# A change to a kernel

A Trainium2 kernel in Tile. Each change is traced through the code before it is run; then its result is given, and at the end why.

## The inputs

From the reference program:

~~~python
D_MODEL = 1024
BATCH = 1
SEQ = 1024
DEPTH = 2
DEC_BATCH = 8
DEC_SEQ = 1
PAST_LEN = 8192
PAGE_SIZE = 128
H_RET = 4
RET_DK = 128
RET_DV = 128
RET_W = H_RET * RET_DV
RET_CHUNK = 128
GM_GROUPS = 4
GM_CH = 128
GM_W = GM_GROUPS * GM_CH
GMLP_CHUNK = 128
MIX_W = RET_W + GM_W
IN_W = 4 * RET_W + 2 * GM_W
D_FF = 2048
CONV_W = 3
ROPE_BASE = 10000.0
EPS = 1e-6
kernel_name = "hybrid_retention_gmlp_convffn_step"
_drawn_inputs = setup_inputs
def setup_inputs(seed: int = 0) -> dict:
    key = jax.random.key(seed)
    ks = jax.random.split(key, 24)
    def nrm(k, shape, s):
        return jax.random.normal(k, shape, jnp.float32) * s
    D = D_MODEL
    return {
        "x_prompt": nrm(ks[0], (BATCH, SEQ, D), 1.0),
        "x_sample": nrm(ks[1], (DEC_BATCH, DEC_SEQ, D), 1.0),
        "state_ret": nrm(ks[2], (DEPTH, DEC_BATCH, H_RET, RET_DK, RET_DV), 0.5),
        "state_conv": nrm(ks[3], (DEPTH, DEC_BATCH, CONV_W - 1, 2 * D_FF), 1.0),
        "c_prompt": nrm(ks[4], (BATCH, D), 1.0),
        "c_sample": nrm(ks[5], (DEC_BATCH, D), 1.0),
        "w_ada": nrm(ks[6], (DEPTH, D, 6 * D), D ** -0.5),
        "b_ada": nrm(ks[7], (DEPTH, 6 * D), 0.01),
        "g_mix": 1.0 + nrm(ks[8], (DEPTH, D), 0.01),
        "w_in": nrm(ks[9], (DEPTH, D, IN_W), D ** -0.5),
        "ret_gn_gain": 1.0 + nrm(ks[10], (DEPTH, RET_W), 0.01),
        "gmlp_ln_gain": 1.0 + nrm(ks[11], (DEPTH, GM_W), 0.01),
        "w_s": nrm(ks[12], (DEPTH, GM_GROUPS, GMLP_CHUNK, GMLP_CHUNK), GMLP_CHUNK ** -0.5),
        "b_s": 1.0 + nrm(ks[13], (DEPTH, GM_GROUPS, GMLP_CHUNK), 0.1),
        "w_out": nrm(ks[14], (DEPTH, MIX_W, D), MIX_W ** -0.5),
        "g_ffn": 1.0 + nrm(ks[15], (DEPTH, D), 0.01),
        "w_up": nrm(ks[16], (DEPTH, D, 2 * D_FF), D ** -0.5),
        "conv_w": nrm(ks[17], (DEPTH, CONV_W, 2 * D_FF), CONV_W ** -0.5),
        "conv_b": nrm(ks[18], (DEPTH, 2 * D_FF), 0.01),
        "w_down": nrm(ks[19], (DEPTH, D_FF, D), D_FF ** -0.5),
        "g_final": 1.0 + nrm(ks[20], (D,), 0.01),
    }
def setup_inputs(seed=0):
    import zlib
    import numpy as np
    out = dict(_drawn_inputs(seed))
    spreads = {}
    factors = {'g_mix': 5.33,
     'ret_gn_gain': 8.0,
     'gmlp_ln_gain': 5.633,
     'g_ffn': 5.493,
     'conv_b': 7.856,
     'g_final': 5.91}
    for name, (base, spread) in spreads.items():
        noise = np.random.default_rng([zlib.crc32(name.encode()), seed]).standard_normal(out[name].shape)
        drawn = base * np.exp(spread * noise) if base else spread * noise
        out[name] = __import__('jax').numpy.asarray(drawn.astype(out[name].dtype))
    for name, factor in factors.items():
        out[name] = (out[name] * factor).astype(out[name].dtype)
    return out
~~~

## The kernel

This version passes the check below. Parts that the changes do not touch are left out, as marked.

~~~python
from contextlib import ExitStack
import concourse.bass as bass
import concourse.tile as tile
from concourse import mybir
from concourse._compat import with_exitstack
F32 = mybir.dt.float32
F32R = mybir.dt.float32r
I32 = mybir.dt.int32
ACTF = mybir.ActivationFunctionType
ALU = mybir.AluOpType
AX = mybir.AxisListType
DEPTH = 2
D = 1024
SEQ = 1024
NB = 8
T = SEQ + NB
CW = 344
NC3 = 3
KT = 8
DFF = 2048
# ... lines 21 to 31 stand in the diff
        self.ready, self.done = 0, False
class Side:
    def __init__(self):
        self.q, self.now = [], 0
    def add(self, gen, after=(), prio=1):
        t = Task(gen, tuple(after), prio)
        i = 0
        while i < len(self.q) and self.q[i].prio <= prio:
# ... lines 40 to 65 stand in the diff
    nc = tc.nc
    cp = ctx.enter_context(tc.tile_pool(name="const", bufs=1))
    lp = ctx.enter_context(tc.tile_pool(name="layer", bufs=1))
    tp = ctx.enter_context(tc.tile_pool(name="slots", bufs=NSLOT))
    sp = ctx.enter_context(tc.tile_pool(name="small", bufs=2))
    pb = ctx.enter_context(tc.tile_pool(name="pbig", bufs=2, space=bass.MemoryType.PSUM))
    pq = ctx.enter_context(tc.tile_pool(name="pside", bufs=2, space=bass.MemoryType.PSUM))
    side = Side()
    count = [0]
    def slot(name, dt=F32):
        count[0] += 1
        return tp.tile([128, SLOT], dt, tag="t", name=f"{name}_{count[0]}")
    def big():
        count[0] += 1
        return pb.tile([128, NC3, 512], F32, tag="big", name=f"big_{count[0]}")
    def sps():
        count[0] += 1
# ... lines 83 to 89 stand in the diff
    ones_m = cp.tile([128, 32], F32, name="ones_m")
    eye8 = cp.tile([8, 8], F32, name="eye8")
    eyeb = cp.tile([128, 8, 8], F32, name="eyeb")
    masks = cp.tile([128, 4, 128], F32, name="masks")
    dec = cp.tile([128, 16], F32, name="dec")
    pars = cp.tile([128, DEPTH, NPAR], F32, name="pars")
    gf = cp.tile([128, 8], F32, name="gf")
    X = cp.tile([128, KT, T], F32, name="X")
    XS = cp.tile([128, KT, NB], F32, name="XS")
    ACS = cp.tile([128, KT, NB], F32, name="ACS")
# ... lines 100 to 153 stand in the diff
        nc.tensor.matmul(out, whi, rlo, start=False, stop=False)
        nc.tensor.matmul(out, wlo, rhi, start=False, stop=stop)
    def block(ps, whi, wlo, rhi, rlo, start, stop):
        for c in range(NC3):
            s = slice(c * CW, (c + 1) * CW)
            nc.tensor.matmul(ps[:, c, 0:CW], whi, rhi[:, s], start=start, stop=False)
        for c in range(NC3):
            s = slice(c * CW, (c + 1) * CW)
            nc.tensor.matmul(ps[:, c, 0:CW], whi, rlo[:, s], start=False, stop=False)
        for c in range(NC3):
# ... lines 164 to 216 stand in the diff
            out=y.bitcast(I32), in0=x.bitcast(I32), scalar1=-0.5, scalar2=float(0x5F1FFFF9),
            op0=ALU.mult, op1=ALU.add)
        tt(out=t, in0=y, in1=y, op=ALU.mult)
        stt(out=t, in0=t, scalar=-0.703952253, in1=x, op0=ALU.mult, op1=ALU.mult)
        stt(out=y, in0=t, scalar=0.703952253 * 2.38924456, in1=y, op0=ALU.add, op1=ALU.mult)
        tt(out=t, in0=y, in1=y, op=ALU.mult)
        tt(out=t, in0=t, in1=x, op=ALU.mult)
        stt(out=t, in0=t, scalar=-10.0 / 3.0, in1=t, op0=ALU.add, op1=ALU.mult)
# ... lines 225 to 239 stand in the diff
                nc.gpsimd.tensor_tensor(out=g, in0=ACS, in1=gate[:, :, 1:9], op=ALU.mult)
# ... lines 241 to 316 stand in the diff
                        out=xs, in0=ps[:, j, 0:n], scalar=gt[:, m, 0:1], in1=xs, op0=ALU.mult, op1=ALU.add)
                if c == 2:
                    sl = slice(ms[0], ms[-1] + 1)
# ... lines 320 to 326 stand in the diff
            self.l, self.mod, self.raw, self.i = l, mod, {}, 0
        def issue(self, upto):
            while self.i < min(upto, 48):
                t = slot("ada")
                nc.sync.dma_start(out=t[:, 0:1024], in_=w_ada[self.l, self.i // 8, self.i % 8])
                self.raw[self.i] = t
                self.i += 1
        def part(self, p, ahead):
            mod = self.mod
            ps = sps()
            for k in range(KT):
                i = p * 8 + k
                self.issue(min(i + ahead, (p + 1) * 8))
                w = self.raw.pop(i)
                for j in range(4):
                    nc.tensor.matmul(
                        ps[32 * j:32 * j + 32, 0:256], scond[:, k, :], w[:, j * 256:(j + 1) * 256],
                        start=(k == 0), stop=(k == KT - 1), tile_position=(0, 32 * j))
                yield
            t = small([128, 256], "adat")
            nc.scalar.activation(out=t, in_=ps[:, 0:256], func=ACTF.Copy)
            yield 2
            ps = sps()
            for n in range(2):
                nc.tensor.transpose(ps[:, n * 128:(n + 1) * 128], t[:, n * 128:(n + 1) * 128], ident)
            src = ps[:, 0:256].rearrange("p (n j b) -> p j n b", n=2, j=4)[:, :, :, 0:9]
            bias = pars[:, self.l, P_ADA + p * 8:P_ADA + (p + 1) * 8].rearrange("p (j n) -> p j n", n=2)
            nc.vector.tensor_tensor(
                out=mod[:, p].rearrange("p (j n) b -> p j n b", n=2), in0=src,
                in1=bias.unsqueeze(3).to_broadcast([128, 4, 2, 9]), op=ALU.add)
            if p in (1, 4):
                g0 = P_GMIX if p == 1 else P_GFFN
                gb = pars[:, self.l, g0:g0 + 8].unsqueeze(2).to_broadcast([128, 8, 9])
                nc.vector.scalar_tensor_tensor(
                    out=mod[:, p], in0=mod[:, p], scalar=1.0, in1=gb, op0=ALU.add, op1=ALU.mult)
    mods = [cp.tile([128, 6, 8, 9], F32, name=f"mod{l}") for l in range(DEPTH)]
    adas = [Ada(l, mods[l]) for l in range(DEPTH)]
    def col(l, c):
        return pars[:, l, c:c + 1]
    def halves(src, dst, evac):
        for hf in range(2):
            ps = sps()
            for q in range(4):
                t0 = (hf * 4 + q) * 128
# ... lines 371 to 373 left out
    def split_act(mix):
        hi, lo = slot("ahi", F32R), slot("alo", F32R)
# ... lines 376 to 378 left out
    class Head:
        def __init__(self, l, h, cos, sin):
            self.l, self.h, self.cos, self.sin = l, h, cos, sin
            self.tasks = []
# ... lines 383 to 404 left out
        def evacs(self):
            return [self.evac_v, self.evac_k, self.evac_q, self.evac_g]
# ... lines 407 to 422 left out
        def task_k(self):
            h = self.h
            kt = slot("kt")
            yield 4
            def ev(hf, ps):
                nc.scalar.activation(
                    out=kt[:, hf * 512:(hf + 1) * 512], in_=ps, func=ACTF.Identity, scale=dec[:, h:h + 1])
# ... lines 430 to 436 stand in the diff
            S = self.S[:, 0:1024].rearrange("p (c e) -> p c e", c=8)
            for hf in range(2):
                ps = sps()
                for q in range(4):
                    t = slice((hf * 4 + q) * 128, (hf * 4 + q + 1) * 128)
# ... lines 442 to 487 left out
        def task_q(self):
# ... lines 489 to 494 left out
            for hf in range(2):
                ps = sps()
                for q in range(4):
                    t = slice((hf * 4 + q) * 128, (hf * 4 + q + 1) * 128)
                    nc.tensor.matmul(ps[:, q * 128:(q + 1) * 128], self.k[:, t], self.q[:, t], start=True, stop=True)
                nc.vector.tensor_tensor(
                    out=at[:, hf * 512:(hf + 1) * 512].rearrange("p (c i) -> p c i", c=4),
                    in0=ps.rearrange("p (c i) -> p c i", c=4),
# ... lines 503 to 509 stand in the diff
                    c = hf * 4 + q
                    t = slice(c * 128, (c + 1) * 128)
# ... lines 512 to 524 left out
        def task_o(self):
            l, h = self.l, self.h
            mix = slot("mix")
            gain = col(l, P_GN + h)
            yield 2
            def ev(hf, ps):
                s = slice(hf * 512, (hf + 1) * 512)
                nc.vector.scalar_tensor_tensor(
                    out=mix[:, s], in0=ps, scalar=gain, in1=self.g[:, s], op0=ALU.mult, op1=ALU.mult)
            yield from halves(self.o, mix, ev)
            ps = sps()
            nc.tensor.transpose(ps[:, 0:8], self.os, ident[0:8, 0:8])
            nc.vector.scalar_tensor_tensor(
# ... lines 538 to 545 stand in the diff
            nc.scalar.activation(out=v3(self.vv), in_=ps[:, :, 0:CW], func=ACTF.Gelu_apprx_tanh)
            self.tasks.append(side.add(self.task_v()))
        def evac_u(self, ps):
            self.u = slot("u")
            nc.scalar.activation(out=v3(self.u), in_=ps[:, :, 0:CW], func=ACTF.Gelu_apprx_tanh)
            self.tasks.append(side.add(self.task_s(), after=self.tasks))
        def evacs(self):
            return [self.evac_vv, self.evac_u]
# ... lines 554 to 570 left out
        def task_v(self):
            l, g = self.l, self.g
            self.vn = slot("vn")
            yield 2
            def ev(hf, ps):
                self.layer_norm(ps, 128, 4, self.vn[:, hf * 512:(hf + 1) * 512])
# ... lines 577 to 592 stand in the diff
            mix, tmp = slot("mix"), slot("tmp")
            yield 2
            for hf in range(2):
                ps = sps()
# ... lines 597 to 609 left out
    class Ffn:
        def __init__(self, l, cbs, acol):
            self.l, self.cbs, self.acol = l, cbs, acol
            self.f, self.tasks = {}, {}
        def get(self, *ps):
            side.drain(*[self.tasks[p] for p in ps])
            return [tuple(t[:, 0:T] for t in self.f.pop(p)) for p in ps]
# ... lines 617 to 633 left out
        def evac_b(self, ps, p):
            c1, c2 = self.c1, self.conv(ps, 16 + p)
            def rest():
                yield 2
                nc.vector.tensor_tensor(out=c2[:, 0:T], in0=c2[:, 0:T], in1=c1[:, 0:T], op=ALU.mult)
                hi, lo = slot("ahi", F32R), slot("alo", F32R)
                nc.scalar.activation(out=hi[:, 0:T], in_=c2[:, 0:T], func=ACTF.Copy)
                yield 2
                nc.vector.tensor_tensor(
                    out=lo[:, 0:T], in0=c2[:, 0:T], in1=hi.bitcast(F32)[:, 0:T], op=ALU.subtract)
                self.f[p] = (hi, lo)
            self.tasks[p] = side.add(rest())
        def evacs(self, p):
# ... lines 647 to 653 stand in the diff
        nc.gpsimd.dma_start(out=dec, in_=cdec)
        nc.gpsimd.dma_start(out=eye8, in_=eye8_d)
        nc.gpsimd.dma_start(out=eyeb, in_=eyeb_d)
        nc.gpsimd.dma_start(out=gf, in_=gfin)
        nc.gpsimd.dma_start(out=XS, in_=xT[:, :, SEQ:T])
        nc.vector.memset(ones_m, RS / D)
        nc.scalar.activation(out=scond, in_=craw, func=ACTF.Silu)
# ... lines 661 to 710 stand in the diff
            if l == 0:
                for p in range(2, 6):
                    ada_t[p] = side.add(adas[0].part(p, 3), after=list(ada_t.values())[-1:], prio=2)
# ... lines 714 to 749 stand in the diff
                if p == 0:
                    joint(ffn.evacs(0), norms)
                    if l + 1 < DEPTH:
                        for q in range(6):
# ... lines 754 to 770 stand in the diff
    import concourse.bacc as _bacc
    import concourse.tile as _tile
    from concourse import mybir as _mybir
    from concourse.bass_utils import run_bass_kernel_spmd as _run
    a = {k: np.asarray(v) for k, v in inputs.items()}
    f32 = np.float32
    L = DEPTH
    def feat(x):
        return np.moveaxis(x.reshape(x.shape[:-1] + (-1, 128)), -1, -2)
    x_all = np.concatenate([a["x_prompt"][0], a["x_sample"][:, 0]], 0)
    xT = x_all.T.reshape(8, 128, T).transpose(1, 0, 2)
    c_all = np.concatenate([a["c_prompt"], a["c_sample"], np.zeros((23, D), f32)], 0)
    cT = c_all.T.reshape(8, 128, 32).transpose(1, 0, 2)
# ... lines 784 to 792 stand in the diff
    wsT = a["w_s"].transpose(0, 3, 1, 2)
    par = np.concatenate([
        feat(a["g_mix"]), feat(a["g_ffn"]), feat(a["ret_gn_gain"]), feat(a["gmlp_ln_gain"]),
# ... lines 796 to 802 stand in the diff
    rope = np.stack([np.concatenate([cos, cos], 0), np.concatenate([-sin, sin], 0)])
    i = np.arange(128, dtype=np.float64)
    g = np.array(GAMMA, np.float64)
# ... lines 806 to 808 left out
    cdec = np.concatenate([s * g[None, :] ** (127.0 - i[:, None]), qd, RS * qd * qd, np.zeros((128, 4))], 1)
    ident = np.eye(128)
# ... lines 811 to 825 stand in the diff
    for name, v in ins.items():
        v = np.ascontiguousarray(v)
        arrays[f"in_{name}"] = v
        args.append(nc.dram_tensor(f"in_{name}", v.shape, _mybir.dt.from_np(v.dtype), kind="ExternalInput").ap())
    for name, shape in outs.items():
        args.append(nc.dram_tensor(f"out_{name}", shape, F32, kind="ExternalOutput").ap())
# ... lines 832 to 838 left out
    return (
        np.ascontiguousarray(y[None, :SEQ]),
        np.ascontiguousarray(y[SEQ:, None]),
        np.ascontiguousarray(o["rp"][:, None]),
# ... lines 843 to 847 stand in the diff
~~~

## The check

Each version is built for the chip and then run in the instruction-level simulator with its race detector on. The run must end, and the outputs must be finite and agree with the reference within bounds. A version can fail by a data race, a semaphore race, a deadlock, NaN or inf, wrong values, a read of memory that it has not written, or a refusal by the build. The simulator fills memory that was never written with NaN and refuses most reads of bytes that still belong to an earlier tile. Tile gives a tile its slot at its first write; tiles of one tag take their slots in the order in which the code first writes them, while other ready work may be reordered; a deadlock over slots is found when the kernel is built.

## Change 1, to the kernel above

~~~diff
--- before.py
+++ after.py
@@ -21,11 +21,18 @@
 EPS = 1e-6
 PAST = 8192
 SLOT = T + 2
-NSLOT = 20
+NSLOT = 21
 QW = CW // 4
 RS = 64.0 / 9.0
 GAMMA = [1.0 - 2.0 ** (-5.0 - h) for h in range(4)]
 P_GMIX, P_GFFN, P_GN, P_LN, P_CW, P_CB, P_ADA, P_W00, P_B0, NPAR = 0, 8, 16, 20, 24, 120, 152, 200, 204, 208
+OUT_GROUPS = ((0, 1, 4), (5, 2), (3, 6, 7))
+DOWN_GROUPS = ((0, 1), (2, 3), (4, 5), (6, 7), (8, 9), (10, 11, 12), (13, 14, 15))
+DOWN_AFTER = {2: 0, 4: 1, 6: 2, 8: 3, 10: 4, 15: 5}
+GROUPS3 = ((0, 1, 2), (3, 4, 5), (6, 7))
+POOL_LO = (0, 2, 3, 5, 6)
+RAW = 2
+KB = 1.31
 class Task:
     def __init__(self, gen, after, prio):
         self.gen, self.after, self.prio = gen, after, prio
@@ -40,26 +47,23 @@
             i += 1
         self.q.insert(i, t)
         return t
-    def tick(self, n=1):
-        for _ in range(n):
-            self.now += 1
-            for t in self.q:
-                if t.ready <= self.now and all(a.done for a in t.after):
-                    self._step(t)
-                    break
-    def _step(self, t):
-        try:
-            t.ready = self.now + (next(t.gen) or 1)
-        except StopIteration:
-            t.done = True
-            self.q.remove(t)
+    def tick(self, us):
+        self.now += us
+        for t in self.q:
+            if t.ready <= self.now and all(a.done for a in t.after):
+                try:
+                    t.ready = self.now + (next(t.gen) or 1.0)
+                except StopIteration:
+                    t.done = True
+                    self.q.remove(t)
+                break
     def drain(self, *tasks):
         while not all(t.done for t in tasks):
-            self.tick()
+            self.tick(0.5)
 @with_exitstack
 def tile_hybrid_decoder_step(
     ctx: ExitStack, tc: tile.TileContext,
-    xT, cT, w_in, w_out, w_up, w_down, w_ada, s_ret, s_conv, wsT, bs, lng, par, gfin,
+    xT, cT, w_in, w_out, w_up, w_down, w_ada, s_ret, s_conv, wsT, bs, par, gfin,
     rope, cmask, cdec, ident_d, eye8_d, eyeb_d,
     yT, acol_o, ncs0_o, rp_o, rs_o, vr_o,
 ):
@@ -83,7 +87,7 @@
         return pq.tile([128, 512], F32, tag="side", name=f"side_{count[0]}")
     def small(shape, name, bufs=2):
         count[0] += 1
-        return sp.tile(shape, F32, tag=name, name=f"{name}_{count[0]}", bufs=bufs)
+        return sp.tile(shape, F32, tag=name, name=f"{name}_{count[0]}", bufs=3 if name == "tok" else bufs)
     def v3(t, off=0):
         return t[:, off:off + T].rearrange("p (c n) -> p c n", c=NC3)
     ident = cp.tile([128, 128], F32, name="ident")
@@ -100,54 +104,82 @@
     Hh = cp.tile([128, KT, T], F32R, name="Hh")
     Hl = cp.tile([128, KT, T], F32R, name="Hl")
     Hhf = Hh.bitcast(F32)
+    vrows = cp.tile([128, DEPTH, 4, NB], F32, name="vrows")
     craw = slot("craw")[:, 0:256].rearrange("p (k b) -> p k b", k=KT)
     scond = cp.tile([128, KT, 32], F32, name="scond")
-    pieces = []
+    pieces, units = [], []
     for l in range(DEPTH):
-        def wi(m):
-            pieces.append(w_in[l, m])
-        def wo(k):
-            pieces.extend([w_out[l, k, 0], w_out[l, k, 1]])
+        def add(*aps):
+            pieces.extend(aps)
+            units.append(len(aps))
         def head(h):
-            for m in (8 + h, 4 + h, h, 12 + h):
-                wi(m)
+            return [w_in[l, m] for m in (8 + h, 4 + h, h, 12 + h)]
         def group(g):
-            wi(20 + g)
-            wi(16 + g)
-        head(0), head(1), group(0), wo(0), group(1), head(2), wo(2), head(3), group(2), group(3), wo(1), wo(3)
+            return [w_in[l, 20 + g], w_in[l, 16 + g]]
+        def rows(w, groups):
+            o = 0
+            for g in groups:
+                yield [w[l, o + i] for i in range(len(g))]
+                o += len(g)
+        out, down = list(rows(w_out, OUT_GROUPS)), list(rows(w_down, DOWN_GROUPS))
+        h0 = head(0)
+        add(*h0[0:2])
+        for p in h0[2:] + head(1) + group(0) + group(1):
+            add(p)
+        add(*out[0])
+        for p in head(2) + head(3) + group(2) + group(3):
+            add(p)
+        add(*out[1])
+        add(*out[2])
         for p in range(16):
-            pieces.extend([w_up[l, p], w_up[l, 16 + p]])
-            if p >= 2 and p % 2 == 0 and p < 14:
-                pieces.extend([w_down[l, p // 2 - 1, 0], w_down[l, p // 2 - 1, 1]])
-        pieces.extend([w_down[l, 6, 0], w_down[l, 6, 1], w_down[l, 7, 0], w_down[l, 7, 1]])
+            if p == 0:
+                add(w_up[l, 0], w_up[l, 16])
+            else:
+                add(w_up[l, p])
+                add(w_up[l, 16 + p])
+            if p in DOWN_AFTER:
+                add(*down[DOWN_AFTER[p]])
+        add(*down[-1])
     class Weights:
         def __init__(self):
-            self.raw, self.split, self.n = {}, {}, 0
-            self.issued = self.done = 0
+            self.raw, self.split = {}, {}
+            self.issued = self.done = self.n = self.unit = 0
         def issue(self, upto):
             while self.issued < min(upto, len(pieces)):
                 t = slot("raw")
                 nc.sync.dma_start(out=t[:, 0:1024], in_=pieces[self.issued])
                 self.raw[self.issued] = t
                 self.issued += 1
-        def prepare(self, upto):
-            while self.done < min(upto, len(pieces)):
-                self.issue(self.done + 1)
-                r = self.raw.pop(self.done)
-                hi, lo = slot("whi", F32R), slot("wlo", F32R)
-                nc.scalar.activation(out=hi[:, 0:1024], in_=r[:, 0:1024], func=ACTF.Copy)
-                nc.vector.tensor_tensor(
-                    out=lo[:, 0:1024], in0=r[:, 0:1024], in1=hi.bitcast(F32)[:, 0:1024], op=ALU.subtract)
-                self.split[self.done] = (hi, lo)
-                self.done += 1
-        def get(self):
-            self.prepare(self.n + 1)
-            w = self.split.pop(self.n)
-            self.n += 1
-            self.issue(self.n + 3)
-            return w
-        def ahead(self, n=1):
-            self.prepare(self.n + n)
+        def prepare(self):
+            i = self.done
+            self.issue(i + 1)
+            r = self.raw.pop(i)
+            hi, lo = slot("whi", F32R), slot("wlo", F32R)
+            nc.scalar.activation(out=hi[:, 0:1024], in_=r[:, 0:1024], func=ACTF.Copy)
+            nc.vector.tensor_tensor(
+                out=lo[:, 0:1024], in0=r[:, 0:1024], in1=hi.bitcast(F32)[:, 0:1024], op=ALU.subtract)
+            self.split[i] = (hi, lo)
+            self.done += 1
+            self.issue(self.done + RAW)
+        def ahead(self, keep=0):
+            if self.unit < len(units) and self.done < self.n + units[self.unit] - keep:
+                self.prepare()
+        def get(self, lazy=0):
+            k = units[self.unit]
+            while self.done < self.n + k - lazy:
+                self.prepare()
+            r = range(self.n, self.n + k)
+            self.n += k
+            self.unit += 1
+            return r
+        def __getitem__(self, i):
+            while self.done <= i:
+                self.prepare()
+            return self.split[i]
+        def tile(self, unit, t):
+            hi, lo = self[unit[t // 8]]
+            c = (t % 8) * 128
+            return hi[:, c:c + 128], lo[:, c:c + 128]
     W = Weights()
     def mm3(out, whi, wlo, rhi, rlo, start, stop):
         nc.tensor.matmul(out, whi, rhi, start=start, stop=False)
@@ -164,53 +196,54 @@
             s = slice(c * CW, (c + 1) * CW)
             nc.tensor.matmul(ps[:, c, 0:CW], wlo, rhi[:, s], start=False, stop=stop)
     def unit(evac):
-        hi, lo = W.get()
+        u = W.get()
         ps = big()
         for k in range(KT):
-            ks = slice(k * 128, (k + 1) * 128)
-            block(ps, hi[:, ks], lo[:, ks], Hh[:, k], Hl[:, k], k == 0, k == KT - 1)
-            if k == 4:
+            hi, lo = W.tile(u, k)
+            block(ps, hi, lo, Hh[:, k], Hl[:, k], k == 0, k == KT - 1)
+            if k in (2, 4, 6):
                 W.ahead()
             if k < KT - 1:
-                side.tick()
+                side.tick(KB)
         evac(ps)
-        side.tick()
+        side.tick(KB)
     def joint(evacs, norms):
-        ws = [W.get(), W.get()]
+        u = W.get()
         pss = [big(), big()]
         for c in range(NC3):
             side.drain(norms[c])
             s = slice(c * CW, (c + 1) * CW)
-            for (hi, lo), ps in zip(ws, pss):
+            for i, ps in enumerate(pss):
                 for k in range(KT):
-                    ks = slice(k * 128, (k + 1) * 128)
-                    mm3(ps[:, c, 0:CW], hi[:, ks], lo[:, ks], Hh[:, k, s], Hl[:, k, s], k == 0, k == KT - 1)
-                    side.tick()
+                    hi, lo = W.tile(u, i * 8 + k)
+                    mm3(ps[:, c, 0:CW], hi, lo, Hh[:, k, s], Hl[:, k, s], k == 0, k == KT - 1)
+                    side.tick(KB / 3)
             if c == 1:
                 W.ahead()
         for e, ps in zip(evacs, pss):
             e(ps)
     def partial(acts, gt, first):
-        for half in range(2):
-            hi, lo = W.get()
-            for j in range(4):
-                m = half * 4 + j
-                ps = big()
-                for k, (ah, al) in enumerate(acts):
-                    ks = slice(k * 512 + j * 128, k * 512 + (j + 1) * 128)
-                    block(ps, hi[:, ks], lo[:, ks], ah, al, k == 0, k == len(acts) - 1)
-                    if k == 0:
-                        side.tick()
-                nc.vector.scalar_tensor_tensor(
-                    out=v3(X[:, m]), in0=ps[:, :, 0:CW], scalar=gt[:, m, 0:1], in1=v3(X[:, m]),
-                    op0=ALU.mult, op1=ALU.add)
-                if j == 2:
-                    W.ahead()
-                if first:
-                    nc.vector.tensor_copy(ACS[:, m], ps[:, 2, CW - NB:CW])
-                else:
-                    nc.vector.tensor_tensor(out=ACS[:, m], in0=ps[:, 2, CW - NB:CW], in1=ACS[:, m], op=ALU.add)
-                side.tick()
+        u = W.get(lazy=1)
+        K = len(acts)
+        for m in range(KT):
+            ps = big()
+            for k, (ah, al) in enumerate(acts):
+                hi, lo = W.tile(u, m * K + k)
+                block(ps, hi, lo, ah, al, k == 0, k == K - 1)
+                if k < K - 1:
+                    side.tick(KB)
+            nc.vector.scalar_tensor_tensor(
+                out=v3(X[:, m]), in0=ps[:, :, 0:CW], scalar=gt[:, m, 0:1], in1=v3(X[:, m]),
+                op0=ALU.mult, op1=ALU.add)
+            if first:
+                nc.vector.tensor_copy(ACS[:, m], ps[:, 2, CW - NB:CW])
+            else:
+                nc.vector.tensor_tensor(out=ACS[:, m], in0=ps[:, 2, CW - NB:CW], in1=ACS[:, m], op=ALU.add)
+            if m < 2 and W.done < u[-1] + 1:
+                W.prepare()
+            elif m >= 3:
+                W.ahead()
+            side.tick(KB)
     def rsqrt(x, y, t):
         tt, stt = nc.vector.tensor_tensor, nc.vector.scalar_tensor_tensor
         nc.vector.tensor_scalar(
@@ -225,15 +258,18 @@
         stt(out=y, in0=t, scalar=5.0, in1=y, op0=ALU.add, op1=ALU.mult)
     def squares(c, ms, hold):
         n = CW if c < 2 else CW - NB
-        t = slot("sq")
+        t = v3(slot("sq"))
         nc.scalar.activation(
-            out=v3(t)[:, 0:len(ms), 0:n], in_=X[:, ms[0]:ms[-1] + 1, c * CW:c * CW + n], func=ACTF.Square)
+            out=t[:, 0:len(ms), 0:n], in_=X[:, ms[0]:ms[-1] + 1, c * CW:c * CW + n], func=ACTF.Square)
         hold.append(t)
-    def norm(c, hold, A, B, gate=None, out=None):
+        if len(hold) == 2:
+            a, b = hold
+            nc.gpsimd.tensor_tensor(out=a[:, :, 0:n], in0=a[:, :, 0:n], in1=b[:, :, 0:n], op=ALU.add)
+    def inv_rms(c, hold, gate=None):
         n = CW if c < 2 else CW - NB
-        s = slice(c * CW, c * CW + n)
-        a, b, d = [v3(t) for t in hold]
+        a, _, d = hold
         tt = nc.vector.tensor_tensor
+        tt(out=d[:, 0:2, 0:n], in0=a[:, 0:2, 0:n], in1=d[:, 0:2, 0:n], op=ALU.add)
         if c == 2:
             if gate is not None:
                 g = small([128, KT, NB], "gs")
@@ -241,76 +277,91 @@
                 nc.gpsimd.tensor_tensor(out=XS, in0=XS, in1=g, op=ALU.add)
             q = small([128, KT, NB], "gs")
             nc.scalar.activation(out=q, in_=XS, func=ACTF.Square)
+        tt(out=d[:, 0, 0:n], in0=d[:, 0, 0:n], in1=d[:, 1, 0:n], op=ALU.add)
+        if c == 2:
             nc.vector.tensor_reduce(
-                out=a[:, 0, n:CW], in_=q.rearrange("p m b -> p b m"), axis=AX.X, op=ALU.add)
-        tt(out=a[:, :, 0:n], in0=a[:, :, 0:n], in1=b[:, :, 0:n], op=ALU.add)
-        tt(out=a[:, 0:2, 0:n], in0=a[:, 0:2, 0:n], in1=d[:, 0:2, 0:n], op=ALU.add)
-        tt(out=a[:, 1, 0:n], in0=a[:, 1, 0:n], in1=a[:, 2, 0:n], op=ALU.add)
-        tt(out=a[:, 0, 0:n], in0=a[:, 0, 0:n], in1=a[:, 1, 0:n], op=ALU.add)
-        yield
+                out=a[:, 2, n:CW], in_=q.rearrange("p m b -> p b m"), axis=AX.X, op=ALU.add)
+        tt(out=a[:, 2, 0:n], in0=d[:, 0, 0:n], in1=a[:, 2, 0:n], op=ALU.add)
+        yield 2.0
         ps = sps()
         for j in range(4):
             nc.tensor.matmul(
-                ps[32 * j:32 * j + 32, 0:QW], ones_m, a[:, 0, j * QW:(j + 1) * QW], start=True, stop=True,
+                ps[32 * j:32 * j + 32, 0:QW], ones_m, a[:, 2, j * QW:(j + 1) * QW], start=True, stop=True,
                 tile_position=(0, 32 * j))
         w = small([128, 3, QW], "rw")
         nc.vector.tensor_scalar(
             out=w[:, 0], in0=ps[:, 0:QW], scalar1=EPS * RS, scalar2=None, op0=ALU.add)
         rsqrt(w[:, 0], w[:, 1], w[:, 2])
-        yield
-        ps = sps()
+        yield 3.0
+        r = sps()
         for j in range(4):
             nc.tensor.matmul(
-                ps[:, j * QW:(j + 1) * QW], ident[:, 32 * j:32 * j + 1].to_broadcast([128, 128]), w[:, 1],
+                r[:, j * QW:(j + 1) * QW], ident[:, 32 * j:32 * j + 1].to_broadcast([128, 128]), w[:, 1],
                 start=True, stop=True)
-        r = small([128, CW], "rt")
-        nc.scalar.activation(out=r, in_=ps[:, 0:CW], func=ACTF.Copy)
-        yield
-        for m0 in (0, 3, 6):
+        return r
+    def samples(r, A, B, out=None):
+        q = small([128, KT, NB], "gs")
+        ss = slice(SEQ, T)
+        rb = r[:, CW - NB:CW].unsqueeze(1).to_broadcast([128, KT, NB])
+        nc.vector.tensor_tensor(out=q, in0=XS, in1=rb, op=ALU.mult)
+        if out is None:
+            yield
+            nc.gpsimd.tensor_tensor(out=q, in0=q, in1=A[:, :, 1:9], op=ALU.mult)
+            nc.gpsimd.tensor_tensor(out=q, in0=q, in1=B[:, :, 1:9], op=ALU.add)
+            nc.scalar.activation(out=Hh[:, :, ss], in_=q, func=ACTF.Copy)
+            nc.gpsimd.tensor_tensor(out=Hl[:, :, ss], in0=q, in1=Hhf[:, :, ss], op=ALU.subtract)
+        else:
+            nc.gpsimd.tensor_tensor(out=q, in0=q, in1=A.to_broadcast([128, KT, NB]), op=ALU.mult)
+            nc.sync.dma_start(out=out[:, :, ss], in_=q)
+    def norm(c, hold, A, B, gate=None, out=None):
+        n = CW if c < 2 else CW - NB
+        s = slice(c * CW, c * CW + n)
+        r = yield from inv_rms(c, hold, gate)
+        yield 1.0
+        late = []
+        for ms in GROUPS3:
             t = v3(slot("nt"))
-            ms = range(m0, min(m0 + 3, KT))
-            for m in ms:
-                tm = t[:, m - m0, 0:n]
+            for j, m in enumerate(ms):
                 nc.vector.scalar_tensor_tensor(
-                    out=tm, in0=X[:, m, s], scalar=A[:, m, 0:1], in1=r[:, 0:n], op0=ALU.mult, op1=ALU.mult)
-                if out is None:
-                    nc.scalar.activation(out=Hh[:, m, s], in_=tm, func=ACTF.Identity, bias=B[:, m, 0:1])
-                    nc.vector.scalar_tensor_tensor(
-                        out=Hl[:, m, s], in0=tm, scalar=B[:, m, 0:1], in1=Hhf[:, m, s],
-                        op0=ALU.add, op1=ALU.subtract)
-                    yield
+                    out=t[:, j, 0:n], in0=X[:, m, s], scalar=A[:, m, 0:1], in1=r[:, 0:n],
+                    op0=ALU.mult, op1=ALU.mult)
             if out is not None:
-                nc.sync.dma_start(out=out[:, m0:m0 + len(ms), s], in_=t[:, 0:len(ms), 0:n])
-                yield
-        if c == 2:
-            q = small([128, KT, NB], "gs")
-            ss = slice(SEQ, T)
-            rb = r[:, n:CW].unsqueeze(1).to_broadcast([128, KT, NB])
-            nc.gpsimd.tensor_tensor(out=q, in0=XS, in1=rb, op=ALU.mult)
-            if out is None:
-                nc.gpsimd.tensor_tensor(out=q, in0=q, in1=A[:, :, 1:9], op=ALU.mult)
-                nc.gpsimd.tensor_tensor(out=q, in0=q, in1=B[:, :, 1:9], op=ALU.add)
-                nc.scalar.activation(out=Hh[:, :, ss], in_=q, func=ACTF.Copy)
-                tt(out=Hl[:, :, ss], in0=q, in1=Hhf[:, :, ss], op=ALU.subtract)
+                nc.sync.dma_start(out=out[:, ms[0]:ms[-1] + 1, s], in_=t[:, 0:len(ms), 0:n])
             else:
-                nc.gpsimd.tensor_tensor(out=q, in0=q, in1=A.to_broadcast([128, KT, NB]), op=ALU.mult)
-                nc.sync.dma_start(out=out[:, :, ss], in_=q)
-    def final_partial(acts, gt, first, A, B, out=None):
-        ws = [W.get() for _ in range(len(acts))]
+                for f in late:
+                    f()
+                late = []
+                for j, m in enumerate(ms):
+                    tm, b = t[:, j, 0:n], B[:, m, 0:1]
+                    if m in POOL_LO:
+                        nc.scalar.activation(out=tm, in_=tm, func=ACTF.Identity, bias=b)
+                        nc.scalar.activation(out=Hh[:, m, s], in_=tm, func=ACTF.Copy)
+                        nc.gpsimd.tensor_tensor(out=Hl[:, m, s], in0=tm, in1=Hhf[:, m, s], op=ALU.subtract)
+                    else:
+                        nc.scalar.activation(out=Hh[:, m, s], in_=tm, func=ACTF.Identity, bias=b)
+                        late.append(lambda tm=tm, b=b, m=m: nc.vector.scalar_tensor_tensor(
+                            out=Hl[:, m, s], in0=tm, scalar=b, in1=Hhf[:, m, s], op0=ALU.add, op1=ALU.subtract))
+            if ms[0] == 0 and c == 2:
+                yield from samples(r, A, B, out)
+            yield 1.0
+        for f in late:
+            f()
+    def final_partial(acts, gt, A, B, out=None):
+        u = W.get(lazy=1)
+        K = len(acts)
         norms = []
         for c in range(NC3):
             n = CW if c < 2 else CW - NB
             s = slice(c * CW, (c + 1) * CW)
             hold = []
-            for ms in ((0, 1, 2), (3, 4, 5), (6, 7)):
+            for ms in GROUPS3:
                 ps = big()
                 for j, m in enumerate(ms):
                     for k, (ah, al) in enumerate(acts):
-                        hi, lo = ws[(k // 2) * 2 + m // 4]
-                        k0 = (k % 2) * 512 + (m % 4) * 128
-                        mm3(ps[:, j, 0:CW], hi[:, k0:k0 + 128], lo[:, k0:k0 + 128], ah[:, s], al[:, s],
-                            k == 0, k == len(acts) - 1)
-                    side.tick(2)
+                        hi, lo = W.tile(u, m * K + k)
+                        mm3(ps[:, j, 0:CW], hi, lo, ah[:, s], al[:, s], k == 0, k == K - 1)
+                    if j < len(ms) - 1:
+                        side.tick(K * KB / 3)
                 for j, m in enumerate(ms):
                     xs = X[:, m, c * CW:c * CW + n]
                     nc.vector.scalar_tensor_tensor(
@@ -320,7 +371,13 @@
                     nc.vector.tensor_tensor(
                         out=ACS[:, sl], in0=ps[:, 0:len(ms), n:CW], in1=ACS[:, sl], op=ALU.add)
                 squares(c, ms, hold)
-            norms.append(side.add(norm(c, hold, A, B, gate=gt if c == 2 else None, out=out), prio=0))
+                if c == 0 and ms[0] == 0:
+                    W[u[-1]]
+                if c >= 1 and out is None:
+                    W.ahead()
+                side.tick(K * KB / 3)
+            norms.append(side.add(
+                norm(c, hold, A, B, gate=gt if c == 2 else None, out=out), after=norms[-1:], prio=0))
         return norms
     class Ada:
         def __init__(self, l, mod):
@@ -430,7 +487,7 @@
             yield from halves(self.k, kt, ev)
             ps = sps()
             nc.tensor.transpose(ps[0:8, 0:128], self.k[:, SEQ:T], ident)
-            ks = small([8, 128], "ks")
+            ks = small([8, 128], "tok")
             nc.scalar.activation(out=ks, in_=ps[0:8, 0:128], func=ACTF.Copy, scale=128.0 ** -0.5)
             yield
             self.S = slot("S")
@@ -503,7 +560,7 @@
                     in1=masks[:, h].unsqueeze(1).to_broadcast([128, 4, 128]), op=ALU.mult)
                 yield
             yield
-            self.o, self.os = slot("o"), small([8, 128], "os")
+            self.o, self.os = slot("o"), small([8, 128], "tok")
             for hf in range(2):
                 ps = sps()
                 for q in range(4):
@@ -538,8 +595,8 @@
                 out=mix[:, SEQ:T], in0=ps[:, 0:8], scalar=gain, in1=self.g[:, SEQ:T], op0=ALU.mult, op1=ALU.mult)
             self.mix = split_act(mix)
     class Group:
-        def __init__(self, l, g, wst, bsb, lnr):
-            self.l, self.g, self.wst, self.bsb, self.lnr = l, g, wst, bsb, lnr
+        def __init__(self, l, g, wst, bsb):
+            self.l, self.g, self.wst, self.bsb = l, g, wst, bsb
             self.tasks = []
         def evac_vv(self, ps):
             self.vv = slot("vv")
@@ -577,16 +634,16 @@
             yield from halves(self.vv, self.vn, ev)
             ps = sps()
             nc.tensor.transpose(ps[0:8, 0:128], self.vv[:, SEQ:T], ident)
-            vr = small([8, 128], "vr")
+            vr = small([8, 128], "tok")
             self.layer_norm(ps, 8, 1, vr)
-            nc.vector.tensor_tensor(out=vr, in0=vr, in1=self.lnr[:, g * 128:(g + 1) * 128], op=ALU.mult)
-            nc.gpsimd.dma_start(out=vr_o[l, :, g * 128:(g + 1) * 128], in_=vr)
             yield 3
             ps = sps()
             nc.tensor.transpose(ps[:, 0:8], vr, ident[0:8, 0:8])
             self.ss = small([128, 8], "ss")
+            vo = vrows[:, l, g]
+            nc.vector.tensor_scalar(out=vo, in0=ps[:, 0:8], scalar1=col(l, P_LN + g), scalar2=None, op0=ALU.mult)
             nc.vector.tensor_scalar(
-                out=self.ss, in0=ps[:, 0:8], scalar1=col(l, P_W00 + g), scalar2=col(l, P_B0 + g),
+                out=self.ss, in0=vo, scalar1=col(l, P_W00 + g), scalar2=col(l, P_B0 + g),
                 op0=ALU.mult, op1=ALU.add)
         def task_s(self):
             l, g = self.l, self.g
@@ -647,7 +704,6 @@
             return [lambda ps: self.evac_a(ps, p), lambda ps: self.evac_b(ps, p)]
     with tc.manual_schedule():
         nc.sync.dma_start(out=craw, in_=cT)
-        adas[0].issue(4)
         nc.gpsimd.dma_start(out=ident, in_=ident_d)
         nc.gpsimd.dma_start(out=pars, in_=par.rearrange("l p n -> p l n"))
         nc.gpsimd.dma_start(out=masks, in_=cmask)
@@ -661,50 +717,77 @@
         def load_x(c):
             s = slice(c * CW, (c + 1) * CW)
             nc.sync.dma_start(out=X[:, :, s], in_=xT[:, :, s])
-        load_x(0)
-        t0 = side.add(adas[0].part(0, 6))
-        t1 = side.add(adas[0].part(1, 6))
+        for c in range(NC3):
+            load_x(c)
+        A, B = mods[0][:, 1], mods[0][:, 0]
+        tn = [slot("tn") for _ in range(KT)]
+        ts_ = small([128, KT, NB], "ts")
+        def prenorm(c):
+            n = CW if c < 2 else CW - NB
+            s = slice(c * CW, c * CW + n)
+            hold = []
+            for ms in GROUPS3:
+                squares(c, ms, hold)
+            yield 0.1
+            r = yield from inv_rms(c, hold)
+            for m in range(KT):
+                nc.vector.tensor_tensor(out=tn[m][:, s], in0=X[:, m, s], in1=r[:, 0:n], op=ALU.mult)
+            if c == 2:
+                rb = r[:, n:CW].unsqueeze(1).to_broadcast([128, KT, NB])
+                nc.vector.tensor_tensor(out=ts_, in0=XS, in1=rb, op=ALU.mult)
+        def modulate(c):
+            n = CW if c < 2 else CW - NB
+            s = slice(c * CW, c * CW + n)
+            for ms in GROUPS3:
+                for m in ms:
+                    tm, sc, sh = tn[m][:, s], A[:, m, 0:1], B[:, m, 0:1]
+                    nc.scalar.activation(out=Hh[:, m, s], in_=tm, func=ACTF.Identity, scale=sc, bias=sh)
+                    nc.vector.tensor_scalar(
+                        out=tm, in0=tm, scalar1=sc, scalar2=sh, op0=ALU.mult, op1=ALU.add)
+                for m in ms:
+                    nc.vector.tensor_tensor(
+                        out=Hl[:, m, s], in0=tn[m][:, s], in1=Hhf[:, m, s], op=ALU.subtract)
+                yield 1.0
+            if c == 2:
+                ss = slice(SEQ, T)
+                nc.gpsimd.tensor_tensor(out=ts_, in0=ts_, in1=A[:, :, 1:9], op=ALU.mult)
+                nc.gpsimd.tensor_tensor(out=ts_, in0=ts_, in1=B[:, :, 1:9], op=ALU.add)
+                nc.scalar.activation(out=Hh[:, :, ss], in_=ts_, func=ACTF.Copy)
+                nc.vector.tensor_tensor(out=Hl[:, :, ss], in0=ts_, in1=Hhf[:, :, ss], op=ALU.subtract)
+        t1 = side.add(adas[0].part(1, 5))
+        t0 = side.add(adas[0].part(0, 5), after=[t1])
+        pre = []
+        for c in range(NC3):
+            pre.append(side.add(prenorm(c), after=pre[-1:], prio=0))
+        side.drain(t1, *pre)
+        W.ahead()
+        W.ahead()
         side.drain(t0)
-        load_x(1)
-        hold = {c: [] for c in range(NC3)}
-        groups = ((0, 1, 2), (3, 4, 5), (6, 7))
-        for ms in groups:
-            squares(0, ms, hold[0])
-        side.drain(t1)
-        load_x(2)
-        A, B = mods[0][:, 1], mods[0][:, 0]
-        norms = [side.add(norm(0, hold[0], A, B), prio=0)]
-        side.drain(norms[0])
-        for c in (1, 2):
-            def later(c=c):
-                for ms in groups:
-                    squares(c, ms, hold[c])
-                yield
-                yield from norm(c, hold[c], mods[0][:, 1], mods[0][:, 0])
-            norms.append(side.add(later(), prio=0))
+        norms = []
+        for c in range(NC3):
+            norms.append(side.add(modulate(c), after=norms[-1:], prio=0))
         for l in range(DEPTH):
             mod = mods[l]
             gt1, gt2 = mod[:, 2], mod[:, 5]
             cos, sin = slot("cos"), slot("sin")
             nc.gpsimd.dma_start(out=cos[:, 0:T], in_=rope[0])
             nc.gpsimd.dma_start(out=sin[:, 0:T], in_=rope[1])
-            wst = lp.tile([128, 4, 128], F32, tag="wst", name=f"wst{l}")
-            bsb = lp.tile([128, 4, 128], F32, tag="bsb", name=f"bsb{l}")
-            lnr = lp.tile([8, 512], F32, tag="lnr", name=f"lnr{l}")
+            wst = lp.tile([128, 4, 128], F32, tag="la", name=f"wst{l}")
+            bsb = lp.tile([128, 4, 128], F32, tag="lb", name=f"bsb{l}")
             nc.gpsimd.dma_start(out=wst, in_=wsT[l])
             nc.gpsimd.dma_start(out=bsb, in_=bs[l].partition_broadcast(128))
-            nc.gpsimd.dma_start(out=lnr, in_=lng[l].partition_broadcast(8))
             nc.gpsimd.affine_select(
                 out=wst, in_=wst, pattern=[[0, 4], [1, 128]], channel_multiplier=-1, base=0,
                 compare_op=ALU.is_ge, fill=0.0)
             heads = [Head(l, h, cos, sin) for h in range(4)]
-            grps = [Group(l, g, wst, bsb, lnr) for g in range(4)]
+            grps = [Group(l, g, wst, bsb) for g in range(4)]
             def run_units(ev):
                 for e in ev:
                     unit(e)
-            def mixes(*objs):
+            def mixes(ks):
+                objs = [(heads + grps)[k] for k in ks]
                 side.drain(*[o.tasks[-1] for o in objs])
-                return [o.mix for o in objs]
+                return [tuple(t[:, 0:T] for t in o.mix) for o in objs]
             ev = heads[0].evacs()
             joint(ev[:2], norms)
             ada_t = {}
@@ -714,36 +797,31 @@
             run_units(ev[2:])
             run_units(heads[1].evacs())
             run_units(grps[0].evacs())
-            a = mixes(heads[0], heads[1])
+            run_units(grps[1].evacs())
             if l == 0:
                 side.drain(ada_t[2])
-            partial([(x[0][:, 0:T], x[1][:, 0:T]) for x in a], gt1, True)
-            run_units(grps[1].evacs())
-            run_units(heads[2].evacs())
-            a = mixes(grps[0], grps[1])
-            partial([(x[0][:, 0:T], x[1][:, 0:T]) for x in a], gt1, False)
-            run_units(heads[3].evacs())
-            run_units(grps[2].evacs())
-            run_units(grps[3].evacs())
-            a = mixes(heads[2], heads[3])
-            partial([(x[0][:, 0:T], x[1][:, 0:T]) for x in a], gt1, False)
-            a = mixes(grps[2], grps[3])
+            partial(mixes(OUT_GROUPS[0]), gt1, True)
+            for h in (2, 3):
+                run_units(heads[h].evacs())
+            for g in (2, 3):
+                run_units(grps[g].evacs())
+            partial(mixes(OUT_GROUPS[1]), gt1, False)
+            a = mixes(OUT_GROUPS[2])
             if l == 0:
                 side.drain(*ada_t.values())
             sc = slot("sconv")
             scv = sc[:, 0:512].rearrange("p (r i b) -> p r i b", r=2, b=8)
             nc.gpsimd.dma_start(out=scv, in_=s_conv[l])
             nc.gpsimd.dma_start(out=ncs0_o[l], in_=s_conv[l, :, 1])
-            cbs = lp.tile([128, 32, 8], F32, tag="cbs", name=f"cbs{l}")
-            acol = lp.tile([128, 32, 10], F32, tag="acol", name=f"acol{l}")
+            cbs = lp.tile([128, 32, 8], F32, tag="la", name=f"cbs{l}")
+            acol = lp.tile([128, 32, 10], F32, tag="lb", name=f"acol{l}")
             def bc(c0):
                 return pars[:, l, c0:c0 + 32].unsqueeze(2).to_broadcast([128, 32, 8])
             nc.gpsimd.tensor_tensor(out=cbs, in0=scv[:, 0], in1=bc(P_CW), op=ALU.mult)
             nc.gpsimd.tensor_tensor(out=scv[:, 1], in0=scv[:, 1], in1=bc(P_CW + 32), op=ALU.mult)
             nc.gpsimd.tensor_tensor(out=cbs, in0=cbs, in1=scv[:, 1], op=ALU.add)
             nc.gpsimd.tensor_tensor(out=cbs, in0=cbs, in1=bc(P_CB), op=ALU.add)
-            norms = final_partial(
-                [(x[0][:, 0:T], x[1][:, 0:T]) for x in a], gt1, False, mod[:, 4], mod[:, 3])
+            norms = final_partial(a, gt1, mod[:, 4], mod[:, 3])
             ffn = Ffn(l, cbs, acol)
             nxt = None
             for p in range(16):
@@ -754,17 +832,17 @@
                             nxt = side.add(adas[l + 1].part(q, 3), after=[nxt] if nxt else [], prio=2)
                 else:
                     run_units(ffn.evacs(p))
-                if p >= 2 and p % 2 == 0 and p < 14:
-                    partial(ffn.get(p - 2, p - 1), gt2, p == 2)
+                if p in DOWN_AFTER:
+                    partial(ffn.get(*DOWN_GROUPS[DOWN_AFTER[p]]), gt2, p == 2)
             if nxt:
                 side.drain(nxt)
             nc.gpsimd.dma_start(out=acol_o[l], in_=acol)
-            partial(ffn.get(12, 13), gt2, False)
-            fs = ffn.get(14, 15)
+            fs = ffn.get(*DOWN_GROUPS[-1])
             if l + 1 < DEPTH:
-                norms = final_partial(fs, gt2, False, mods[l + 1][:, 1], mods[l + 1][:, 0])
+                norms = final_partial(fs, gt2, mods[l + 1][:, 1], mods[l + 1][:, 0])
             else:
-                norms = final_partial(fs, gt2, False, gf.unsqueeze(2), None, out=yT)
+                norms = final_partial(fs, gt2, gf.unsqueeze(2), None, out=yT)
+        nc.gpsimd.dma_start(out=vr_o, in_=vrows)
         side.drain(*norms)
 def kernel(**inputs):
     import numpy as np
@@ -784,9 +862,10 @@
     def cols(w):
         m = w.shape[2] // 128
         return w.reshape(L, 8, 128, m, 128).transpose(0, 3, 2, 1, 4).reshape(L, m, 128, 1024)
-    def rows(w):
-        g = w.shape[1] // 256
-        return w.reshape(L, g, 2, 128, 2, 512).transpose(0, 1, 4, 3, 2, 5).reshape(L, g, 2, 128, 1024)
+    def rows(w, groups):
+        t = w.reshape(L, -1, 128, 8, 128)
+        o = np.concatenate([t[:, list(g)].transpose(0, 3, 1, 2, 4).reshape(L, -1, 128, 128) for g in groups], 1)
+        return o.reshape(L, -1, 8, 128, 128).transpose(0, 1, 3, 2, 4).reshape(L, -1, 128, 1024)
     w_ada = a["w_ada"].reshape(L, 8, 128, 6, 1024).transpose(0, 3, 1, 2, 4)
     s_ret = a["state_ret"].transpose(0, 2, 3, 1, 4)
     s_conv = a["state_conv"].reshape(L, NB, 2, 32, 128).transpose(0, 4, 2, 3, 1)
@@ -796,7 +875,8 @@
         feat(a["conv_w"]).transpose(0, 2, 1, 3).reshape(L, 128, 96), feat(a["conv_b"]), feat(a["b_ada"]),
         np.repeat(a["w_s"][:, None, :, 0, 0], 128, 1), np.repeat(a["b_s"][:, None, :, 0], 128, 1),
     ], 2)
-    freq = np.exp(f32(-np.log(10000.0)) * np.arange(64, dtype=f32) / f32(64)).astype(f32)
+    arg = (f32(-np.log(10000.0)) * np.arange(64, dtype=f32) / f32(64)).astype(f32)
+    freq = np.exp(arg.astype(np.float64)).astype(f32)
     pos = np.concatenate([np.arange(SEQ), np.full(NB, PAST)]).astype(f32)
     ang = (pos[None, :] * freq[:, None]).astype(f32)
     cos, sin = np.cos(ang.astype(np.float64)).astype(f32), np.sin(ang.astype(np.float64)).astype(f32)
@@ -811,15 +891,15 @@
     eye8 = np.eye(8)
     eyeb = np.tile(np.eye(8)[None], (128, 1, 1))
     ins = {
-        "xT": xT, "cT": cT, "w_in": cols(a["w_in"]), "w_out": rows(a["w_out"]), "w_up": cols(a["w_up"]),
-        "w_down": rows(a["w_down"]), "w_ada": w_ada, "s_ret": s_ret, "s_conv": s_conv, "wsT": wsT,
-        "bs": a["b_s"], "lng": a["gmlp_ln_gain"], "par": par, "gfin": feat(a["g_final"]),
+        "xT": xT, "cT": cT, "w_in": cols(a["w_in"]), "w_out": rows(a["w_out"], OUT_GROUPS), "w_up": cols(a["w_up"]),
+        "w_down": rows(a["w_down"], DOWN_GROUPS), "w_ada": w_ada, "s_ret": s_ret, "s_conv": s_conv, "wsT": wsT,
+        "bs": a["b_s"], "par": par, "gfin": feat(a["g_final"]),
         "rope": rope.astype(f32), "cmask": cmask.astype(f32), "cdec": cdec.astype(f32), "ident": ident.astype(f32),
         "eye8": eye8.astype(f32), "eyeb": eyeb.astype(f32),
     }
     outs = {
         "yT": (128, 8, T), "acol": (L, 128, 32, 10), "ncs0": (L, 128, 32, NB), "rp": (L, 4, 128, 128),
-        "rs": (L, 4, 128, NB, 128), "vr": (L, NB, 512),
+        "rs": (L, 4, 128, NB, 128), "vr": (128, L, 4, NB),
     }
     nc = _bacc.Bacc("TRN2", target_bir_lowering=False, num_devices=1)
     arrays, args = {}, []
@@ -843,5 +923,5 @@
         np.ascontiguousarray(ac[:, None, 0:2]),
         np.ascontiguousarray(o["rs"].transpose(0, 3, 1, 2, 4)),
         np.ascontiguousarray(np.stack([b1, ac[:, 2:10]], 2)),
-        np.ascontiguousarray(o["vr"][:, :, None]),
+        np.ascontiguousarray(o["vr"].transpose(1, 3, 2, 0).reshape(L, NB, 1, 512)),
     )
~~~

### Trace

1. The hunks in order.
- Constants: `NSLOT` 20 to 21 (tag "t"); group tables, `POOL_LO`, `RAW`, `KB`.
- `Side.tick`: the trace-time clock becomes fractional; instruction order changes.
- Signature drops `lng`; `small` gives tag "tok" 3 bufs.
- New `vrows` [128,2,4,8]; `pieces`/`units` regrouped; `Weights` gains `tile`, lazy `get`.
- `unit`, `joint`, `partial` index weights through `W.tile`; PSUM tag "big".
- `squares` adds on GpSimd; `inv_rms` leaves `r` in PSUM tag "side"; `samples`, `norm` rewritten.
- `final_partial`: K from 2 or 4 acts to 3; norms chained.
- `ks`, `os`, `vr` share "tok"; `lnr` removed; gain applied after the transpose.
- Prologue: 8 "tn" slots, `ts_`, `prenorm`, `modulate`.
- `wst`/`cbs` share "la", `bsb`/`acol` share "lb".
- Main loop regrouped; `vr_o` stored at the end.
- Host: `rows`, `freq`, `vr` layout.

2. Does SBUF hold it? Bytes per partition. One more slot: 1034×4 = 4136, about 4160 padded.
- Freed in "layer": `lnr` 2048, `cbs` 1024, `acol` 1280, together 4352.
- Freed in "small": "rt" 2×1376 = 2752; ks/os/vr 3×1024 become 3×512, saving 1536.
- Added: `vrows` 256, "ts" 512.
Net: 4160+768−4352−2752−1536 < 0. The footprint shrinks.

3. Do `units` match the calls to `W.get`? Producer order per layer: pair; 2+4+2+2 = 10 singles; out[0]; 4+4+2+2 = 12 singles; out[1]; out[2].
Consumer: `joint(ev[:2])`; `ev[2:]` 2, head1 4, grp0 2, grp1 2; `partial`; heads 2,3 and grps 2,3 give 12; `partial`; `final_partial`. The FFN loop has pair, singles, `DOWN_AFTER` in the same positions, and down[6] last. Group sizes sum to 8 and 16, each index once.

4. Weight layout. Host `rows` orders tiles of a group as (m, k), index m·K+k, eight per piece. A group of K has 8K tiles, so K pieces, aligned at offset `o`. `W.tile(u, m*K+k)` with K=3: m=0,k=0 is piece 0, column 0; m=3,k=1 is t=10, piece 1, column 256; m=7,k=2 is t=23, piece 2, column 896. `mixes` maps k 0–3 to heads and 4–7 to groups; the old code paired `wo(0)` with heads 0,1 and `wo(2)` with groups 0,1, the same row order. With `lazy=1` the missing piece is made before its first use.

5. Are activations ready? `OUT_GROUPS[0]` = (0,1,4) follows head0, head1, grp0. `(5,2)` follows grp1 and head2. `DOWN_AFTER` p=2 takes (0,1), p=10 takes (8,9), p=15 takes (10,11,12), all already run; `ffn.get` drains them. `first` is true once for each of the two residual branches.

6. Sum of squares. `hold` = a (m0–2), b (m3–5), d (m6,7 in rows 0:2). GpSimd: a += b. Then d[0:2] = a[0:2]+d[0:2], d0 += d1, a2 = d0+a2: all eight terms, and d row 2, never written, is never read. For c=2, n=336; `a[:,2,336:344]` is written by `tensor_reduce`, so the matmuls over 4×86 = 344 columns read written bytes only. The GpSimd add has SBUF operands only.

7. `r` in PSUM. Four matmuls fill columns 0:344 of one bank with `start=True, stop=True`. The Trainium skill, PSUM — Partial Sum Buffer, states that the first-matmul flag clears bits and not data, and that VectorE may take at most one tensor input from PSUM. Readers: `scalar_tensor_tensor(in0=X, in1=r)`, `tt(in0=XS, in1=rb)`, `tn[m]`: one PSUM input each. The old GpSimd read of `rb` moved to `nc.vector` in `samples`, which keeps GpSimd off PSUM.

8. Can `r` deadlock tag "side" (2 bufs) while held over the yields of `norm`? A second allocation after `r` needs `r`'s slot, and its writer sits on TensorE before `r`'s last VectorE readers only if traced inside the window. Norms are prio 0 and chained by `after=norms[-1:]`. The window is one `yield 1.0`, then three groups. Within it, lower-priority tasks step only on ticks when norm is not ready. In `final_partial` ticks are 1.31, so norm is ready each tick and takes it. In `joint` ticks are 0.437 and drain ticks 0.5: `joint` drains norms[0] to [2], and at layer entry and at FFN p=0 heads, groups, FFN and Ada tasks were drained beforehand (`side.drain(*ada_t.values())`, `side.drain(nxt)`); new Ada tasks are added after `joint`. No other `sps()` enters the window among the printed lines.

9. Prologue. `prenorm` reads `r` with no yield after `inv_rms` returns. The Ada part 1 tile `ps` is held over k=0..7 while prenorm allocates `ps` and `r`. Trace: prenorm(0) steps at now 0.5 (squares), 1.0 (`inv_rms` up to `yield 2.0`, ready 3.0). Ada takes ticks 1.5 and 2.5: k=0, k=1, writing side tile A. At 3.0 prenorm writes tile B (second slot), read at once, ready 6.0. Ada steps at 3.5, 4.5, 5.5: k=2,3,4. At 6.0 prenorm writes `r`, tile C.

10. Which slot does C take? B is released after the `tensor_scalar` that reads it; A stays live to k=7. Slots come from a free pool at first write, so C takes B's slot. Prenorm(1) and (2) repeat this one tile at a time beside A or Ada's second tile. At most two side tiles are live, so no cycle forms. Ada's interleaved accumulation keeps its own bank, since live tiles do not share one.

11. Tag "t" peak, 21 slots. Prologue: `tn` 8, sq 3, ada ≤5, raw 2, two splits 4, `craw` released early. Ada part 1 finishes near now 12, before prenorm(2) ends; part 0 then holds ≤5: 8+3+5 = 16; after `W.ahead()` twice: 8+4+2+5 = 19. `cos`, `sin` are traced only after `side.drain(t0)`, past the last read of every ada tile issued so far: 8+4+2+2 = 16. `final_partial`: acts 6, weights 6, sq 3+3, nt up to 3, raw 2, next split 2–4 would pass the limit if all were live at once; sq of the previous chunk frees early, but that takes off only 3, so this count stays open. The head temporaries are in left-out lines, so the mid-layer peak cannot be formed.

12. `modulate`: ScalarE writes Hh from `tm`, VectorE then overwrites `tm` in place; the tile dependency orders that read before the write. Hl = tm − Hh recovers the VectorE value. `tn[m][:, s]` and `ts_` are written in `prenorm`, drained first; `mods[0][:,1]` and `[:,0]` by t1 and t0, both drained.

13. Shared tags. `cbs` takes "la" after `mixes(OUT_GROUPS[2])`; grp2's last task is drained by nothing named there. `OUT_GROUPS` lists k=6 (grp2) in group 2, so it is drained; all `wst`, `bsb` readers precede. Layer 1's `bsb` load follows the `acol_o` store on GpSimd. "tok" holds ks, os, vr in 3 slots; some uses are in left-out lines.

14. `vrows[:, l, g]` is written for all 8 pairs before the final store; host transpose (l,b,g,p) gives [L,8,1,512]. `P_LN+g` is the per-feature gain after the transpose, as `lnr` was before.

15. No certain fault follows from the printed lines. The riskiest new access is `r` held in "side" across yields, closed by `after=norms[-1:], prio=0`; slot pressure on "t" and "tok" leaves a possible build deadlock. A pass is forecast.

Verdict before the run: it passes the check (chance of passing: 62 in 100).

### Result

The version passed the check.

## Why change 1 passed

A near version deadlocked:

~~~text
DeadlockException: Deadlock detected!
Tile side_41_225 (needed by I-226, InstMatmult from kernel.py::298) is waiting for a slot of tag 'side' of pool 'pside' (bufs=2); all of that tag's slots are held by side_25_179, side_39_210.
Tile rw_40_215 (needed by I-216, InstTensorScalarPtr from kernel.py::292) is waiting for a slot of tag 'rw' of pool 'small' (bufs=2); all of that tag's slots are held by rw_21_148, rw_24_169.
If the tiles on a line above must be live at the same time, raise bufs= for their tag or give some of them another tag.
  line 907, in kernel: with _tile.TileContext(nc) as tc:
~~~

From that version to this one:

~~~diff
--- before.py
+++ after.py
@@ -377,5 +377,6 @@
                     W.ahead()
                 side.tick(K * KB / 3)
-            norms.append(side.add(norm(c, hold, A, B, gate=gt if c == 2 else None, out=out), prio=0))
+            norms.append(side.add(
+                norm(c, hold, A, B, gate=gt if c == 2 else None, out=out), after=norms[-1:], prio=0))
         return norms
     class Ada:
@@ -756,10 +757,14 @@
         t1 = side.add(adas[0].part(1, 5))
         t0 = side.add(adas[0].part(0, 5), after=[t1])
-        pre = [side.add(prenorm(c), prio=0) for c in range(NC3)]
+        pre = []
+        for c in range(NC3):
+            pre.append(side.add(prenorm(c), after=pre[-1:], prio=0))
         side.drain(t1, *pre)
         W.ahead()
         W.ahead()
         side.drain(t0)
-        norms = [side.add(modulate(c), prio=0) for c in range(NC3)]
+        norms = []
+        for c in range(NC3):
+            norms.append(side.add(modulate(c), after=norms[-1:], prio=0))
         for l in range(DEPTH):
             mod = mods[l]
~~~

The weakest place is the prologue, where `inv_rms` holds a "rw" tile across `yield 3.0` and takes two "side" tiles, while Ada part 1 keeps a "side" tile over k=0..7. Both tags have 2 bufs. The rule comes from the message and the check: a tile waits at its first write until a slot of its tag is free.

In the near version the three `prenorm` tasks interleave, and the `count` suffixes reproduce the message. Chunks 0 and 1 take rw_21 and rw_24, Ada takes side_25 and ada tiles 26–38, and chunk 2 takes side_39. Chunk 2's `tensor_scalar` (I-216) needs rw_40, but rw_21 is freed only by chunk 0's `r` matmuls (I-226). Those need side_41, and rw_24 waits likewise on chunk 1's `r` matmuls, whose "side" tile comes later still. side_39 is freed only by I-216, and side_25 only after Ada's k=7, whose last three weight tiles of tag "t" are first written after the `tn` tiles, which need chunk 0's `r` in side_41. The build found the cycle, so no program resulted.

`pre.append(side.add(prenorm(c), after=pre[-1:], prio=0))` prevents it. Each chunk finishes before the next starts, so one "rw" tile is live, and chunk c's `ps` is read before its `r` is written, leaving one slot beside Ada's. `modulate` allocates neither tag, so its chaining plays no part in this message. The pass says nothing about the chip (not run).

The trace in hindsight. Steps 9–10 decided it, and their tick times hold. They assumed the chunks run "one tile at a time" without quoting `after=pre[-1:]`, never counted tag "rw", and step 15 named the chain on `norm` instead.

Step 11 is false: "ada ≤5". `part(1, 5)` runs first with `self.i` = 0, so `issue(13)` makes 13 tiles. "part 0 then holds ≤5" is false too, since its 8 tiles are already issued. "near now 12" recounts to 13.5. Step 1 is false in "K from 2 or 4 acts": both old calls of `final_partial` passed 2. Step 8's "second allocation after `r` needs `r`'s slot" holds only while the other slot stays held, since slots come from a free pool. Step 13's "drained by nothing named there" is false, as its next sentence shows: `mixes(OUT_GROUPS[2])` drains grp2.

Step 11's mid-layer peak and step 13's "tok" count rested on left-out lines. The clean build settles both doubts: no slot deadlock on "t" or "tok".

To carry over. When a change interleaves several generator tasks that hold pool tiles across yields, step the trace-time clock by hand and count live tiles of every tag they allocate, small SBUF tags included, against bufs. Find the line that serializes the tasks, and recount prefetch depth when the order of parts changes.
